# A change to a kernel

A Trainium2 kernel in raw Bass. Each change is traced through the code before it is run; then its result is given, and at the end why.

## The inputs

From the reference program:

~~~python
D_MODEL = 1024
BATCH = 1
SEQ = 512
DEPTH = 1
CHUNK = 64
HEAD_DIM = 64
N_HEADS_FOX = 8
N_HEADS_CHUNK = 8
WIDTH_FOX = N_HEADS_FOX * HEAD_DIM
WIDTH_CHUNK = N_HEADS_CHUNK * HEAD_DIM
LEFT_CHUNKS = 8
BAND_CHUNKS = LEFT_CHUNKS + 1
REL_CLIP = 128
Q_BLOCK = 128
D_FF = 2816
CONV_WIDTH = 3
LN_EPS = 1e-5
N_MOD = 6
PROJ_SIZES = (WIDTH_FOX, WIDTH_FOX, WIDTH_FOX, N_HEADS_FOX,
              WIDTH_CHUNK, WIDTH_CHUNK, WIDTH_CHUNK, D_MODEL, D_MODEL)
PROJ_COLS = sum(PROJ_SIZES)
N_META = 16
EPS = 1e-6
ATT_HEADS = 8
ATT_KV_HEADS = 2
ATT_HEAD_DIM = 64
WINDOW = 128
WINDOW_CHUNKS = WINDOW // CHUNK
GLA_HEADS = 4
GLA_DK = 64
GLA_DV = 128
GLA_GATE_RANK = 16
GLA_GATE_TEMP = 16.0
ATT_Q = ATT_HEADS * ATT_HEAD_DIM
ATT_KV = ATT_KV_HEADS * ATT_HEAD_DIM
GLA_QK = GLA_HEADS * GLA_DK
GLA_V = GLA_HEADS * GLA_DV
SPLITS = (ATT_Q, ATT_KV, ATT_KV, GLA_QK, GLA_QK, GLA_V, GLA_V, GLA_GATE_RANK, D_MODEL, D_MODEL)
_drawn_inputs = setup_inputs
def setup_inputs(seed=0):
    out = dict(first_inputs(seed))
    for name, value in second_inputs(seed + 1).items():
        if name != "x":
            out[name + "_2"] = value
    return out
def setup_inputs(seed=0):
    import zlib
    import numpy as np
    out = dict(_drawn_inputs(seed))
    spreads = {}
    factors = {'rel_bias': 4.532,
     'conv_b': 8.0,
     'b_ada': 5.327,
     'ln1_b': 4.207,
     'ln2_b': 4.463,
     'ffn1_norm_2': 5.965,
     'mix_norm_2': 4.459,
     'gla_gate_b_2': 4.647,
     'gla_out_norm_2': 23.419,
     'att_sinks_2': 64.0,
     'ffn2_norm_2': 21.76}
    for name, (base, spread) in spreads.items():
        noise = np.random.default_rng([zlib.crc32(name.encode()), seed]).standard_normal(out[name].shape)
        drawn = base * np.exp(spread * noise) if base else spread * noise
        out[name] = __import__('jax').numpy.asarray(drawn.astype(out[name].dtype))
    for name, factor in factors.items():
        out[name] = (out[name] * factor).astype(out[name].dtype)
    return out
~~~

## The kernel

This version passes the check below. Parts that the changes do not touch are left out, as marked.

~~~python
from contextlib import ExitStack
import concourse.bass as bass
from concourse import mybir
FP32 = mybir.dt.float32
F32R = mybir.dt.float32r
BF16 = mybir.dt.bfloat16
ACT = mybir.ActivationFunctionType
ALU = mybir.AluOpType
AX = mybir.AxisListType
P = 128
D = 1024
KT = D // P
SEQ = 512
META = 16
TOK = SEQ + META
HALF = TOK // 2
NB = SEQ // P
HEAD = 64
HEADS = 8
CHUNK = 64
D_FF = 2816
FT = D_FF // P
# ... lines 23 to 36 left out
WC = KT * 2 * P
# ... lines 38 to 46 left out
STAGES = [("first", [WC] * 2, 2), ("forget", [WF] * 2, 0), ("front", [WC] * 14, 14), ("merge1", [WC] * 8, 8),
# ... lines 48 to 50 left out
          ("up3", [WC] * FT, FT), ("down3", [WD] * 2 * KT, KT)]
FRONT = [("Q", 0, 2), ("K", 0, 4), ("V", 0, 0), ("Q", 1, 3), ("K", 1, 5), ("V", 1, 1),
         ("Q", 0, 8), ("K", 0, 10), ("V", 0, 6), ("Q", 1, 9), ("K", 1, 11), ("V", 1, 7),
         ("G", 0, 12), ("G", 1, 15), ("G", 2, 18), ("G", 3, 21)]
# ... lines 55 to 62 stand in the diff
TILE_MMS = KT * 3 * 2
BACK = [("low", 0, 0), ("Q", 0, 72), ("Q", 1, 73), ("KV", 0, 74), ("gq", 0, 75), ("gk", 0, 76), ("gv", 0, 77),
        ("gv", 1, 78), ("gr", 0, 79), ("gr", 1, 80), ("gate", 0, 81), ("gate", 1, 84), ("gate", 2, 87), ("gate", 3, 90)]
BATCH_OF = [0, 1, 2, 3, 5, 7, 9, 11, 13, 14, 15, 16, 17, 18]
# ... lines 67 to 83 left out
def slot_of(n, woven=WOVEN):
    done = 0
# ... lines 86 to 92 left out
        self.c, self.at, self.words, self.held, self.n = chunk, array_index, words, held, n_batches
def plan():
    stages, c, held, seen = {}, 0, [0, 0], {}
    for name, words, nb in STAGES:
# ... lines 97 to 103 left out
class At:
    def __init__(self, base, step=0, i=0):
        self.base, self.step, self.i = base, step, i
    def __add__(self, k):
        return At(self.base + k, self.step, self.i)
    @property
    def n(self):
        return self.step * self.i + self.base if self.step else self.base
    @property
    def half(self):
        return (self.step // 2) * self.i + self.base // 2 if self.step else self.base // 2
    @property
    def odd(self):
        return self.base % 2
def build_program(nc, wts, wfg, wlow, wdown, wada, cond, vecs, xT, metaT, gate_w, band_rel, cf, cb, cw, cs, out):
    st, words = plan()
    n_chunks = len(words)
    with ExitStack() as ctx:
        def sb(name, shape, dt, scope=ctx):
            return scope.enter_context(nc.sbuf_tensor(name, shape, dt))
        sems = {}
        def sem(name):
            if name not in sems:
                sems[name] = ctx.enter_context(nc.semaphore(name))
# ... lines 128 to 133 stand in the diff
            PT_lo = sb("PT_lo", [P, 2, NB, 2 * P], F32R, over)
        X = sb("X", [P, KT, TOK], FP32)
        H_hi = sb("H_hi", [P, KT, TOK], F32R)
        with ExitStack() as over:
            SQ = sb("SQ", [P, KT, TOK], FP32, over)
        H_lo = sb("H_lo", [P, KT, TOK], F32R)
        T = sb("T", [P, 3 * 2 * TOK], FP32)
        V = sb("V", [P, VEC_COLS], FP32)
        CF = sb("CF", [P, 3 * P], FP32)
        mod = sb("mod", [P, ADA], FP32)
        mod1 = sb("mod1", [P, ADA], FP32)
        inv_d = sb("inv_d", [P, P], FP32)
        eps_ln = sb("eps_ln", [P, 1], FP32)
# ... lines 147 to 154 left out
        BAND = T[:, 0:2 * D].rearrange("p (h c) -> p h c", h=HEADS)
# ... lines 156 to 159 left out
        ident, exch, tri = CF[:, 0:P], CF[:, P:2 * P], CF[:, 2 * P:3 * P]
# ... lines 161 to 163 left out
        with ExitStack() as over:
            N1 = sb("N1", [P, KT, TOK], FP32, over)
            N2 = sb("N2", [P, KT, TOK], FP32, over)
            DEV = sb("DEV", [P, TOK], FP32, over)
            INV = sb("INV", [P, TOK], FP32, over)
# ... lines 169 to 185 left out
            silu_c = sb("silu_c", [P, D], FP32, over)
# ... lines 187 to 202 left out
            ST = sb("ST", [HEAD, SEQ], FP32, over)
            BC = sb("BC", [P, 2, KT], FP32, over)
            BS = sb("BS", [P, 4], FP32, over)
            SC = sb("SC", [P, 8 + 4, NB], FP32, over)
        with ExitStack() as over:
            O2G_hi = sb("O2G_hi", [P, 4, SEQ], F32R, over)
            O2G_lo = sb("O2G_lo", [P, 4, SEQ], F32R, over)
            GB = sb("GB", [P, KT, SEQ], FP32, over)
# ... lines 211 to 216 left out
            GR = sb("GR", [P, GLA_HEADS, SEQ], FP32, over)
# ... lines 218 to 238 left out
        PS = ctx.enter_context(nc.psum_tensor("PS", [P, 8, 512], FP32))
        w_loaded = [sem("w_loaded0"), sem("w_loaded1")]
        w_hi, w_lo = sem("w_hi"), sem("w_lo")
# ... lines 242 to 265 left out
        def win_unit(t):
            pair, half, i = t // (2 * NB), t % 2, t % (2 * NB) // 2
# ... lines 268 to 282 left out
        def front_bank(k, m):
            return 2 * (k % 2) + m
# ... lines 285 to 291 left out
        PAIR_COUNTS = ({"mean": 1, "centred": KT, "squared": KT, "variance": 1, "deviation": 2, "scaled": 2 * KT},
                       {"rounded": KT, "done": KT})
        C_SQUARE, C_SPREAD, C_DEV1, C_INV1, C_SHIFT, C_VAR2, C_DEV2, C_INV2, C_MEAN, C_CROSS, C_VAR1, C_POWER = range(12)
        def turned():
# ... lines 296 to 301 stand in the diff
                self.gain, self.bias, self.to, self.src_ready = gain, bias, to, src_ready
            def sem(self, what):
                return sem(f"{self.family}_{what}")
            @property
            def family(self):
                return "late" if self.to == "late" else "norm"
# ... lines 308 to 315 stand in the diff
                    return self.sums if self.to == "late" else 0
                if (what == "scaled" and self.to in ("N", "late")) or (what == "rounded" and self.to not in ("H", "late")):
                    return 0
                return KT if what in ("centred", "squared", "scaled", "rounded", "done") else 1
            def reach(self, what, value):
                return self.sem(what), value + sum(m.count(what) for m in norms[:self.number] if m.family == self.family)
            def src(self, k):
                return X[:, k, self.at:self.at + self.tok]
            def centred(self, k):
                return N1[:, k, 0:self.tok] if self.center and self.number else self.src(k)
# ... lines 326 to 331 left out
            def spread(self, bank):
                return PS[:, bank:bank + 1, :] if self.tok == SEQ else PS[:, bank:bank + 2, 0:HALF]
# ... lines 334 to 352 left out
        LN_IN, LN_1, LN_MID, LN_2, RMS_1, RMS_MIX, RMS_2, RMS_OUT = norms
# ... lines 354 to 360 left out
        def kv_at(m, n):
            bank = 4 + 2 * m + (n - 1) % 2
            col = 3 if n == 0 else (n - 1) // 2
# ... lines 364 to 392 left out
        def walk(eng, split, s, n, per, body, after_first=None, ahead=False):
# ... lines 394 to 421 left out
        def _(sp):
            def load(src, c):
                if not (c.step == 0 and c.base < 2):
                    sp.wait_ge(w_lo, (c + -1).n)
                n = src.shape[-1]
                sp.dma_start(W_raw[:, c.odd, 0:n], src).then_inc(w_loaded[c.odd], 16)
            def pick(arr, n):
                return arr[bass.ds(n, 1)].rearrange("o p n -> (o p) n")
            def load_stage(name):
# ... lines 431 to 451 left out
                with sp.Fori(0, len(plain) // 2) as i:
                    for k in range(2):
                        load(pick(arr, 2 * i + (s.at + k)), At(s.c + k, 2, i))
            def load_ada(g):
# ... lines 456 to 472 stand in the diff
            for k in range(KT):
                sp.wait_ge(*RMS_OUT.reach("done", k + 1))
                sp.dma_start(out[:, k, :], N2[:, k, 0:SEQ]).then_inc(sem("stored"), 16)
            sp.wait_ge(sem("stored"), 16 * KT)
        @block.gpsimd
        def _(pool):
# ... lines 479 to 483 left out
            rows = bass.AP(tensor=band_rel.tensor, offset=0, ap=[[1, P], [3 * P, HEADS], [1, 2 * P]])
# ... lines 485 to 499 left out
        def _(pe):
            def mm(*a, **kw):
                return nc.tensor.matmul(*a, **kw)
            def chunk_ready(c):
                pe.wait_ge(w_lo, (c + 1).n)
# ... lines 505 to 508 left out
            def tile_ready(ready, k):
                if ready is not None:
                    pe.wait_ge(*ready(k))
            def normed(n):
                return lambda k: n.reach("done", k + 1)
            def merged(name):
                return lambda k: (sem("merged_lo"), MERGED[name] + k // 2 + 2 + (name == "merge2"))
            def feature_tile(outs, slot, off, stride, ks, act_hi, act_lo, start=True, stop=True, ready=None):
                for n, k in enumerate(ks):
                    tile_ready(ready, k)
                    a = off + n * stride
                    wh, wl = W_hi[:, slot, a:a + P], W_lo[:, slot, a:a + P]
# ... lines 521 to 569 left out
            def norm(n, after):
                for g in range(2):
                    if after[g]:
                        pe.wait_ge(psum_free[g], after[g])
                if n.center:
                    statistic(n, 4, n.src, lambda k: wait_src(pe, n, k), n.sem("mean"))
                statistic(n, 6, lambda k: SQ[:, k, 0:n.tok], lambda k: pe.wait_ge(*n.reach("squared", k + 1)), n.sem("variance"))
# ... lines 577 to 637 left out
            def front_project(s, k, ready=None):
# ... lines 639 to 641 left out
                if FRONT[k][0] == "V":
                    for blk in range(NB):
                        o = PS[:, front_bank(k, blk // 2), blk % 2 * 256:blk % 2 * 256 + 256]
                        tok0 = META + blk * P
                        for kt in range(KT):
                            wh, wl = (w[:, c.odd, kt * 2 * P:(kt + 1) * 2 * P] for w in (W_hi, W_lo))
                            xh, xl = H_hi[:, kt, tok0:tok0 + P], H_lo[:, kt, tok0:tok0 + P]
# ... lines 649 to 652 left out
                else:
                    for m in range(2):
                        for kt in range(KT):
# ... lines 656 to 658 left out
                            wh, wl = W_hi[:, c.odd, a:a + P], W_lo[:, c.odd, a:a + P]
                            xh, xl = H_hi[:, kt, META:TOK], H_lo[:, kt, META:TOK]
                            for n, (w, x) in enumerate(((wh, xh), (wh, xl), (wl, xh))):
                                yield
                                last = mm(PS[:, front_bank(k, m), :], w, x, start=kt == 0 and n == 0,
                                          stop=kt == KT - 1 and n == 2)
                last.then_inc(w_used, 1)
            def first_projections():
# ... lines 667 to 686 stand in the diff
            def win_scores(t):
                pair = [(score_bank(u), *win_unit(u)) for u in (t, t + 1)]
                i = pair[0][5]
# ... lines 690 to 704 left out
            def win_output(phase):
                for half in range(2):
# ... lines 707 to 710 left out
                    for n, (j, at, to, w) in enumerate(values):
                        for m, part in enumerate((PTW_hi, PTW_lo)):
                            last = mm(o[:, to:to + w], VW[:, j, half, :], part[:, half, at:at + w],
# ... lines 714 to 720 stand in the diff
                    last = mm(PS[:, 1, :], inv_d[:, :], LN_1.src(k), start=False, stop=k == KT - 1)
                last.then_inc(LN_1.sem("mean"), 1)
                pe.wait_ge(sem("pair_set"), 8)
                for k in range(KT):
                    pe.wait_ge(*LN_1.reach("centred", k + 1))
                    mm(PS[0:32, 3, :], SW[:, k, 0, :], N1[:, k, 0:SEQ], start=k == 0, stop=k == KT - 1)
# ... lines 727 to 738 stand in the diff
                    last.then_inc(sem("norm_spread"), 1)
            def pair_up():
                s = st["up1"]
                def tile(k, kt):
                    c, b = At(s.c + k), At(k)
                    for m in range(2):
                        a = kt * 2 * P + m * P
                        wh, wl = W_hi[:, c.odd, a:a + P], W_lo[:, c.odd, a:a + P]
                        xh, xl = H_hi[:, kt, META:TOK], H_lo[:, kt, META:TOK]
# ... lines 748 to 765 left out
            def column_norm(n, after):
                pe.wait_ge(sem("presummed"), PRESUMMED["down1"] + KT - 3)
                mm(PS[:, 1, :], inv_d[:, :], presum(), start=True, stop=False)
                for k in (KT - 2, KT - 1):
                    wait_src(pe, n, k)
                    last = mm(PS[:, 1, :], inv_d[:, :], n.src(k), start=False, stop=k == KT - 1)
# ... lines 772 to 791 stand in the diff
                pe.wait_ge(sem("presummed"), PRESUMMED["down3"] + KT - 2)
                pe.wait_ge(psum_free[0], st["down3"].held[0] + KT // 2)
                for blk in range(NB):
                    mm(PS[:, blk, 0:1], SQ[:, 0, blk * P:(blk + 1) * P], inv_d[:, 0:1], start=True, stop=False)
                pe.wait_ge(*n.reach("squared", KT))
                for blk in range(NB):
# ... lines 798 to 804 stand in the diff
                for o, (t0, tn) in n.outs(n.late_bank):
                    last = mm(o, inv_d[:, :], total[:, 0, t0:t0 + tn], start=True, stop=True)
                last.then_inc(n.sem("variance"), 1)
# ... lines 808 to 1050 left out
            def down(name, tok, held):
                s = st[name]
                with pe.Fori(0, KT // 2) as i:
                    for b2 in range(2):
                        b = At(b2, 2, i)
                        for half in range(2):
# ... lines 1057 to 1059 left out
                                group_free(s, b)
                            pe.wait_ge(sem("hidden_lo"), held + ((FH - 1) // 2 + 1 if half == 0 else FH))
                            ks = range(FH * half, FH * half + FH)
# ... lines 1063 to 1069 stand in the diff
                c = At(s.c + half)
                chunk_ready(c)
                last = feature_tile([(score_bank(1), (META, SEQ))], c.odd, 0, P, range(4 * half, 4 * half + 4),
                                    H_hi, H_lo, start=half == 0, stop=half == 1)
# ... lines 1074 to 1078 left out
            pe.wait_ge(sem("const_loaded"), 32)
# ... lines 1080 to 1115 left out
        def _(act):
            def activate(*a, **kw):
                return nc.scalar.activation(*a, **kw)
            def split(c, size):
                act.wait_ge(w_loaded[c.odd], (c.half + 1) * 16)
                if not (c.step == 0 and c.base < 2):
                    act.wait_ge(w_used, (c + -1).n)
                activate(W_hi[:, c.odd, 0:size], W_raw[:, c.odd, 0:size], ACT.Copy).then_inc(w_hi, 1)
# ... lines 1124 to 1129 left out
                activate(H_hi[:, k, n.at:n.at + n.tok], n.src(k), ACT.Copy, scale=n.gain(k)).then_inc(n.sem("rounded"), 1)
# ... lines 1131 to 1133 left out
                    activate(N1[:, k, 0:n.tok], n.src(k), ACT.Square).then_inc(n.sem("squared"), 1)
# ... lines 1135 to 1141 left out
                activate(square_tile(k), n.src(k), ACT.Square).then_inc(n.sem("squared"), 1)
# ... lines 1143 to 1145 left out
                         ).then_inc(n.sem("deviation"), 1)
            def norm(n, between=lambda: None, before_root=lambda: None, after_tile=lambda k: None):
                if n.center:
                    for k in range(KT):
                        act.wait_ge(*n.reach("centred", k + 1))
                        activate(SQ[:, k, 0:n.tok], n.centred(k), ACT.Square).then_inc(n.sem("squared"), 1)
                else:
                    for k in range(KT):
                        wait_src(act, n, k)
                        if n is RMS_1 and k == 0:
                            act.wait_ge(sem("meta_loaded"), 16)
                        activate(SQ[:, k, 0:n.tok], n.src(k), ACT.Square).then_inc(n.sem("squared"), 1)
                before_root()
                act.wait_ge(*n.reach("variance", 1))
                activate(halves(DEV[:, 0:n.tok], n.tok), n.spread(6), ACT.Sqrt, bias=(eps_ln if n.center else eps_rms)[:, :]
                         ).then_inc(n.sem("deviation"), 1)
                between()
                if n.to == "N":
                    return
                for k in range(KT):
                    act.wait_ge(*n.reach("scaled", k + 1))
                    dst = H_hi[:, k, n.at:n.at + n.tok] if n.to == "H" else n.src(k)
                    if n.bias is None:
                        ins = activate(dst, N2[:, k, 0:n.tok], ACT.Copy)
                    else:
                        ins = activate(dst, N2[:, k, 0:n.tok], ACT.Identity, bias=n.bias(k))
                    ins.then_inc(n.sem("rounded" if n.to == "H" else "done"), 1)
                    if k:
                        after_tile(k - 1)
                after_tile(KT - 1)
# ... lines 1176 to 1401 left out
            def up_first(name):
                s = st[name]
                def body(i, step, k):
# ... lines 1405 to 1411 left out
                    for m in range(2):
                        col = i * 2 + (k * FT + m)
                        activate((TA, TB)[k][:, m, 0:SEQ], PS[:, 4 * b.odd + 2 * m, :], ACT.Identity,
                                 bias=vec("conv_b", col), scale=vec("conv_w", col + 2 * 2 * FT)
# ... lines 1416 to 1420 left out
            def up_second(name, tok, n, squares_left):
# ... lines 1422 to 1426 left out
                def body(i, step, k):
# ... lines 1428 to 1430 left out
                    else:
                        act.wait_ge(sem("hidden_prod"), i + (HIDDEN[name] + 2))
                        activate(G_hi[:, bass.ds(i * 2, 2), 0:tok], TC[:, :, 0:tok], ACT.Copy).then_inc(sem("hidden_hi"), 1)
                walk(act, split, s, FH, 2, body, root)
            def column_norm(n, after_tile):
# ... lines 1436 to 1442 stand in the diff
                    activate(n.src(k), N2[:, k, 0:SEQ], ACT.Identity, bias=n.bias(k)).then_inc(n.sem("done"), 1)
# ... lines 1444 to 1449 stand in the diff
                    wait_src(act, n, k)
                    activate(SQ[:, k, 0:SEQ], n.src(k), ACT.Square).then_inc(n.sem("squared"), 1)
                act.wait_ge(*n.reach("variance", 1))
                activate(SC[:, C_DEV1, :], PS[:, 0:NB, 0], ACT.Sqrt, bias=eps_rms[:, :]).then_inc(n.sem("deviation"), 1)
            def pair_norm():
                one_, two = LN_1, LN_MID
# ... lines 1456 to 1464 stand in the diff
                    activate(one_.src(k), N2[:, k, 0:SEQ], ACT.Identity, bias=one_.bias(k))
                    act.wait_ge(*one_.reach("scaled", 2 * k + 2))
                    activate(H_hi[:, k, META:TOK], N1[:, k, 0:SEQ], ACT.Identity, bias=two.bias(k)).then_inc(two.sem("rounded"), 1)
            def scale_residual(name, n, per):
                s = st[name]
                def body(i, step, k):
                    if k == 0:
                        if name == "out1":
                            act.wait_ge(sem("x_again"), 16)
                        activate(X[:, bass.ds(i * (KT // n), KT // n), META:TOK], X[:, bass.ds(i * (KT // n), KT // n), META:TOK],
                                 ACT.Copy, scale=ALPHA).then_inc(sem(f"{name}_alpha"), 1)
                walk(act, split, s, n, per, body, ahead=name == "down1")
            def only_split(name, n, per):
                walk(act, split, st[name], n, per, lambda i, step, k: None)
# ... lines 1479 to 1487 stand in the diff
                ins = activate(PICK[at:at + HEADS, :], ident[0:HEADS, 0:HEADS], ACT.Copy)
            s = st["first"]
# ... lines 1490 to 1538 left out
        def _(dve):
            vector = nc.vector
            def split(c, size):
                dve.wait_ge(w_hi, (c + 1).n)
                vector.tensor_tensor(W_lo[:, c.odd, 0:size], W_raw[:, c.odd, 0:size],
                                     W_hi[:, c.odd, 0:size].bitcast(FP32), ALU.subtract).then_inc(w_lo, 1)
# ... lines 1545 to 1550 left out
                                            ).then_inc(n.sem("done"), 1)
# ... lines 1552 to 1560 left out
                vector.reciprocal(RS[:, 0:n.tok], RS[:, 0:n.tok]).then_inc(n.sem("inverse"), 1)
# ... lines 1562 to 1572 left out
                vector.reciprocal(RS[:, :], RS[:, :]).then_inc(n.sem("inverse"), 1)
                dve.wait_ge(*n.reach("inverse", 1))
            def leave(n, k):
                dve.wait_ge(*n.reach("rounded", k + 1))
                hi = H_hi[:, k, n.at:n.at + n.tok].bitcast(FP32)
                lo = H_lo[:, k, n.at:n.at + n.tok]
                if n.bias is None:
                    ins = vector.tensor_tensor(lo, N2[:, k, 0:n.tok], hi, ALU.subtract)
                else:
                    ins = vector.scalar_tensor_tensor(out=lo, in0=N2[:, k, 0:n.tok], scalar=n.bias(k), in1=hi,
                                                      op0=ALU.add, op1=ALU.subtract)
                ins.then_inc(n.sem("done"), 1)
            def norm(n, between=lambda: None, before_scale=lambda: None, after_tile=lambda k: None):
                if n.center:
                    dve.wait_ge(*n.reach("mean", 1))
                    for k in range(KT):
                        vector.tensor_tensor(halves(n.centred(k), n.tok), halves(n.src(k), n.tok), n.spread(4),
                                             ALU.subtract).then_inc(n.sem("centred"), 1)
                between()
                dve.wait_ge(*n.reach("deviation", 1))
                vector.reciprocal(INV[:, 0:n.tok], DEV[:, 0:n.tok]).then_inc(n.sem("inverse"), 1)
                before_scale()
                dve.wait_ge(*n.reach("inverse", 1))
                for k in range(KT):
                    vector.scalar_tensor_tensor(out=N2[:, k, 0:n.tok], in0=n.centred(k), scalar=n.gain(k),
                                                in1=INV[:, 0:n.tok], op0=ALU.mult, op1=ALU.mult
                                                ).then_inc(n.sem("done" if n.to == "N" else "scaled"), 1)
                    if n.to == "H" and k:
                        leave(n, k - 1)
                    if k >= 3:
                        after_tile(k - 3)
                for k in range(KT - 3, KT):
                    after_tile(k)
                if n.to == "H":
                    leave(n, KT - 1)
# ... lines 1608 to 1986 left out
            def add_to_presum(i, m):
                if isinstance(i, int) and i == 0:
                    if m == 1:
                        vector.tensor_tensor(presum(), LN_2.src(0), LN_2.src(1), ALU.add).then_inc(sem("presummed"), 1)
                elif not isinstance(i, int):
                    dve.wait_ge(sem("presummed"), i * 2 + (PRESUMMED["down1"] + m - 1))
                    x = X[:, bass.ds(i * 2 + m, 1), META:TOK].rearrange("p o t -> p (o t)")
                    vector.tensor_tensor(presum(), presum(), x, ALU.add).then_inc(sem("presummed"), 1)
            def out_squares():
                for k in range(1, KT - 1):
                    dve.wait_ge(*RMS_OUT.reach("squared", k + 1))
# ... lines 1998 to 2017 stand in the diff
                    if k >= 3:
                        after_tile(k - 3)
                for k in range(KT - 3, KT):
                    after_tile(k)
            def out_norm():
# ... lines 2023 to 2029 stand in the diff
            def set_done(ins, n):
                ins.then_inc(sem("pair_set"), 1)
# ... lines 2032 to 2049 left out
            def pair_residual():
# ... lines 2051 to 2053 left out
                for k in range(4):
# ... lines 2055 to 2061 left out
                    for m in range(2):
                        f = 2 * k + m
                        vector.scalar_tensor_tensor(out=n.src(f), in0=pview(At(k), m, SEQ)[:, 0, :], scalar=modv1("g1")(f),
                                                    in1=n.src(f), op0=ALU.mult, op1=ALU.add).then_inc(sem("residual"), 1)
                    dve.wait_ge(sem("residual"), 2 * k + 2)
                    dve.sem_inc(psum_free[k % 2], 1)
                    if k == 0:
# ... lines 2069 to 2075 stand in the diff
                dve.wait_ge(*one_.reach("mean", 1))
                for k in range(KT):
                    vector.tensor_tensor(N1[:, k, 0:SEQ], one_.src(k), PS[:, 1, :], ALU.subtract).then_inc(one_.sem("centred"), 1)
# ... lines 2079 to 2088 stand in the diff
                column(vector.tensor_tensor(c(C_SQUARE), c(C_MEAN), c(C_MEAN), ALU.mult), 2)
                column(vector.tensor_tensor(c(C_SPREAD), c(C_POWER), c(C_SQUARE), ALU.subtract), 3)
                dve.wait_ge(*one_.reach("deviation", 1))
# ... lines 2092 to 2096 left out
                dve.wait_ge(*one_.reach("deviation", 2))
                vector.reciprocal(c(C_INV2), c(C_DEV2)).then_inc(sem("norm_column"), 1)
                def low(k):
                    dve.wait_ge(*two.reach("rounded", k + 1))
                    vector.scalar_tensor_tensor(out=H_lo[:, k, META:TOK], in0=N1[:, k, 0:SEQ], scalar=two.bias(k),
                                                in1=H_hi[:, k, META:TOK].bitcast(FP32), op0=ALU.add, op1=ALU.subtract
# ... lines 2103 to 2120 stand in the diff
                low(KT - 1)
            def up_first(name):
                s = st[name]
                dve.sem_inc(sem("hidden_prod"), 1)
# ... lines 2125 to 2171 left out
            def take_first(*groups):
                for g in groups:
                    dve.wait_ge(sem(f"ada_ahead{g}"), 16)
                    for t in range(*ADA_GROUPS[g]):
                        dot(t, ada_ahead(t))
# ... lines 2177 to 2180 left out
            def first_modulation(g):
# ... lines 2182 to 2185 left out
                dve.wait_ge(sem("mod_first_sum"), g + 1)
                vector.tensor_scalar(first_mod(mod1, 1, g), first_mod(mod, 1, g), 1.0, None, ALU.add).then_inc(sem("mod_first"), 1)
# ... lines 2188 to 2217 stand in the diff
                                     ).then_inc(sem(done + "_sum"), 1)
                dve.wait_ge(sem(done + "_sum"), 1)
                vector.tensor_scalar(mod1[:, c0:c1], mod[:, c0:c1], 1.0, None, ALU.add).then_inc(sem(done), 1)
# ... lines 2221 to 2320 left out
    wts = []
# ... lines 2322 to 2335 left out
    ident = np.eye(P, dtype=np.float32)
# ... lines 2337 to 2342 left out
    reach = (kpos // CHUNK <= qpos // CHUNK) & (kpos // CHUNK >= qpos // CHUNK - 2)
# ... lines 2344 to 2378 left out
~~~

## The check

Each version is built for the chip and then run in the instruction-level simulator with its race detector on. The run must end, and the outputs must be finite and agree with the reference within bounds. A version can fail by a data race, a semaphore race, a deadlock, NaN or inf, wrong values, a read of memory that it has not written, or a refusal by the build. The simulator fills memory that was never written with NaN and refuses most reads of bytes that still belong to an earlier tile.

## Change 1, to the kernel above

~~~diff
--- before.py
+++ after.py
@@ -55,8 +55,10 @@
 LEAD = 3
 LAG = 2
 PAIR_LAG = 3
-PAIR_COLUMNS = 9
-PRESUMMED = {"out1": 0, "down1": 5, "down3": 10}
+PRESUMMED = {"in": 0, "out1": 4, "down1": 9, "down3": 14}
+TURNS = {"in": 0, "pair": 1, "two": 2}
+COLUMNS = {"in": 0, "pair": 3, "two": 12}
+SPREADS = {"in": 0, "pair": 1, "two": 4, "out": 5}
 UNITS = 2 * HEADS * NB
 STEPS = UNITS + 3
 WOVEN = [9] * 48 + [11] * 2 + [10] * 17
@@ -128,6 +130,8 @@
             return sems[name]
         W_raw = sb("W_raw", [P, 2, WC], FP32)
         W_hi = sb("W_hi", [P, 2, WC], F32R)
+        with ExitStack() as over:
+            W_first = sb("W_first", [P, 2, WC], FP32, over)
         W_lo = sb("W_lo", [P, 2, WC], F32R)
         with ExitStack() as over:
             PT_hi = sb("PT_hi", [P, 2, NB, 2 * P], F32R, over)
@@ -296,6 +300,10 @@
             return PS[:, 5, 0:NB * HEAD].rearrange("p (b h c) -> p h c b", h=2, c=32)[:, :, 0:2, :]
         def presum():
             return SQ[:, 0, 0:SEQ]
+        ST_IN = DEV[0:HEAD, 0:SEQ]
+        SC_IN = INV[:, 0:12 * NB].rearrange("p (c b) -> p c b", b=NB)
+        def first_step(k, what):
+            return 8 * (k // 4) + 4 * (what == "hi") + k % 4 + 1
         class Norm:
             def __init__(self, number, at, tok, center, gain, bias, to, src_ready):
                 self.number, self.at, self.tok, self.center = number, at, tok, center
@@ -308,8 +316,10 @@
             def count(self, what):
                 if self.number in (1, 2):
                     return PAIR_COUNTS[self.number - 1].get(what, 0)
-                if self.number == 3 and what == "inverse":
+                if self.number in (0, 3) and what == "inverse":
                     return 0
+                if self.number == 0 and what == "rounded":
+                    return 2 * KT
                 if what in ("mean", "centred") and not self.center:
                     return 0
                 if what == "added":
@@ -456,17 +466,15 @@
                 t0, t1 = ADA_GROUPS[g]
                 dst = A_low[:, t0:t1, :] if t0 < ADA_LOW else A_high[:, t0 - ADA_LOW:t1 - ADA_LOW, :]
                 sp.dma_start(dst, wada[t0:t1].rearrange("s p n -> p s n")).then_inc(sem(f"ada_ahead{g}"), 16)
-            sp.dma_start(silu_c[:, :], cond).then_inc(sem("cond_loaded"), 16)
-            load_ada(0)
             for h in range(2):
                 sp.dma_start(X[:, 4 * h:4 * h + 4, META:TOK], xT[:, 4 * h:4 * h + 4, :]).then_inc(sem(f"x_loaded{h}"), 16)
-            for g in range(1, 4):
+            sp.dma_start(silu_c[:, :], cond).then_inc(sem("cond_loaded"), 16)
+            for g in range(4):
                 load_ada(g)
-            load(pick(wts, FRONT[0][2]), At(0))
-            for g in range(4, 6):
-                load_ada(g)
-            load(pick(wts, FRONT[1][2]), At(1))
-            for g in range(6, 8):
+            for k in range(2):
+                sp.dma_start(W_first[:, k, :], pick(wts, FRONT[k][2])).then_inc(sem(f"first_loaded{k}"), 16)
+                sp.sem_inc(w_loaded[k], 16)
+            for g in range(4, 8):
                 load_ada(g)
             for name, _, _ in STAGES[1:]:
                 load_stage(name)
@@ -667,20 +675,16 @@
                 def tile(k, kt):
                     for m in range(2):
                         a = kt * 2 * P + m * P
-                        wh, wl = W_hi[:, k, a:a + P], W_lo[:, k, a:a + P]
-                        xh, xl = H_hi[:, kt, META:TOK], H_lo[:, kt, META:TOK]
-                        for n, (w, x) in enumerate(((wh, xh), (wh, xl), (wl, xh))):
-                            last = mm(PS[:, front_bank(k, m), :], w, x, start=kt == 0 and n == 0, stop=kt == KT - 1 and n == 2)
+                        last = mm(PS[:, front_bank(k, m), :], W_first[:, k, a:a + P], N2[:, kt, 0:SEQ], start=kt == 0, stop=kt == KT - 1)
                     return last
-                chunk_ready(At(0))
+                for k in range(2):
+                    pe.wait_ge(sem(f"first_loaded{k}"), 16)
                 for kt in range(KT + LAG):
                     if kt < KT:
-                        tile_ready(normed(LN_IN), kt)
+                        pe.wait_ge(*LN_IN.reach("rounded", first_step(kt, "tile")))
                         last = tile(0, kt)
                         if kt == KT - 1:
                             last.then_inc(w_used, 1)
-                    if kt == LAG:
-                        chunk_ready(At(1))
                     if kt >= LAG:
                         last = tile(1, kt - LAG)
                 last.then_inc(w_used, 1)
@@ -714,7 +718,7 @@
                                       start=False, stop=n == len(values) - 1 and m == 1)
                 last.then_inc(sem("att_pv"), 1)
             def pair_sums():
-                pe.wait_ge(sem("presummed"), 5)
+                pe.wait_ge(sem("presummed"), PRESUMMED["out1"] + 5)
                 mm(PS[:, 1, :], inv_d[:, :], N1[:, KT - 2, 0:SEQ], start=True, stop=False)
                 for k in (KT - 2, KT - 1):
                     wait_src(pe, LN_1, k)
@@ -727,12 +731,12 @@
                     pe.wait_ge(*LN_1.reach("squared", k + 1))
                     last = mm(PS[32:64, 3, :], SW[:, k, 1, :], SQ[:, k, 0:SEQ], start=k == 0, stop=k == KT - 1, skip_group_check=True)
                 last.then_inc(LN_1.sem("variance"), 1)
-                pe.wait_ge(sem("norm_rows"), 1)
+                pe.wait_ge(sem("norm_rows"), TURNS["pair"] + 1)
                 for blk in range(NB):
                     last = nc.tensor.transpose(PS[:, 5, blk * HEAD:(blk + 1) * HEAD], ST[:, blk * P:(blk + 1) * P], ident[0:HEAD, 0:HEAD])
                 last.then_inc(sem("norm_turned"), 1)
                 for bank, col, ready in ((7, C_INV1, 4), (1, C_SHIFT, 5), (3, C_INV2, 9)):
-                    pe.wait_ge(sem("norm_column"), ready)
+                    pe.wait_ge(sem("norm_column"), COLUMNS["pair"] + ready)
                     for blk in range(NB):
                         last = mm(PS[:, bank, blk * P:(blk + 1) * P], SC[:, col, blk:blk + 1].to_broadcast([P, P]), ident,
                                   start=True, stop=True)
@@ -772,20 +776,31 @@
                 last.then_inc(n.sem("mean"), 1)
                 for g in range(2):
                     pe.wait_ge(psum_free[g], after[g])
+                column_sums(n, "two", ST, SC)
+            def column_sums(n, where, rows, cols):
                 for k in range(KT):
                     pe.wait_ge(*n.reach("squared", k + 1))
                     r = 32 * (k % 2)
                     last = mm(PS[r:r + 32, 6, :], inv_d[:, 0:32], SQ[:, k, 0:SEQ], start=k < 2, stop=k >= KT - 2, skip_group_check=True)
                 last.then_inc(n.sem("variance"), 1)
-                pe.wait_ge(sem("norm_rows"), 2)
+                pe.wait_ge(sem("norm_rows"), TURNS[where] + 1)
                 for blk in range(NB):
-                    last = nc.tensor.transpose(PS[:, 5, blk * HEAD:(blk + 1) * HEAD], ST[:, blk * P:(blk + 1) * P], ident[0:HEAD, 0:HEAD])
+                    last = nc.tensor.transpose(PS[:, 5, blk * HEAD:(blk + 1) * HEAD], rows[:, blk * P:(blk + 1) * P], ident[0:HEAD, 0:HEAD])
                 last.then_inc(sem("norm_turned"), 1)
-                pe.wait_ge(sem("norm_column"), PAIR_COLUMNS + 3)
-                spread(C_INV1).then_inc(sem("norm_spread"), 1)
-            def spread(col):
+                pe.wait_ge(sem("norm_column"), COLUMNS[where] + 3)
+                spread(cols).then_inc(sem("norm_spread"), 1)
+            def first_norm():
+                n = LN_IN
+                for j in range(KT // 2):
+                    pe.wait_ge(sem("presummed"), PRESUMMED["in"] + j + 1)
+                    last = mm(PS[:, 4, :], inv_d[:, :], N2[:, j, 0:SEQ], start=j == 0, stop=j == KT // 2 - 1)
+                last.then_inc(n.sem("mean"), 1)
+                pe.wait_ge(sem("const_loaded"), 32)
+                column_sums(n, "in", ST_IN, SC_IN)
+            def spread(cols):
                 for blk in range(NB):
-                    last = mm(PS[:, 7, blk * P:(blk + 1) * P], SC[:, col, blk:blk + 1].to_broadcast([P, P]), ident, start=True, stop=True)
+                    last = mm(PS[:, 7, blk * P:(blk + 1) * P], cols[:, C_INV1, blk:blk + 1].to_broadcast([P, P]), ident,
+                              start=True, stop=True)
                 return last
             def out_norm():
                 n = RMS_OUT
@@ -798,7 +813,7 @@
                     last = mm(PS[:, blk, 0:1], SQ[:, KT - 1, blk * P:(blk + 1) * P], inv_d[:, 0:1], start=False, stop=True)
                 last.then_inc(n.sem("variance"), 1)
                 pe.wait_ge(*n.reach("inverse", 1))
-                spread(C_INV1).then_inc(sem("norm_spread"), 1)
+                spread(SC).then_inc(sem("norm_spread"), 1)
             def late_root(n):
                 pe.wait_ge(*n.reach("added", n.sums))
                 total = TA if n is RMS_MIX else N1
@@ -1063,7 +1078,7 @@
                             feature_tile(outs_of(b, 0, tok, 0), c.odd, 0, P, ks, G_hi, G_lo,
                                          start=half == 0, stop=half == 1).then_inc(w_used, 1)
             pe.wait_ge(sem("consts"), 1)
-            norm(LN_IN, (0, 0))
+            first_norm()
             first_projections()
             s = st["forget"]
             for half in range(2):
@@ -1436,7 +1451,7 @@
                 for k in range(KT):
                     act.wait_ge(*n.reach("centred", k + 1))
                     activate(SQ[:, k, 0:SEQ], n.centred(k), ACT.Square).then_inc(n.sem("squared"), 1)
-                act.wait_ge(sem("norm_column"), PAIR_COLUMNS + 2)
+                act.wait_ge(sem("norm_column"), COLUMNS["two"] + 2)
                 activate(SC[:, C_DEV1, :], SC[:, C_VAR1, :], ACT.Sqrt, bias=eps_ln[:, :]).then_inc(n.sem("deviation"), 1)
                 for k in range(KT):
                     act.wait_ge(*n.reach("scaled", k + 1))
@@ -1444,6 +1459,20 @@
                     if k:
                         after_tile(k - 1)
                 after_tile(KT - 1)
+            def first_norm():
+                n = LN_IN
+                for k in range(KT):
+                    act.wait_ge(*n.reach("centred", k + 1))
+                    activate(SQ[:, k, 0:SEQ], n.src(k), ACT.Square).then_inc(n.sem("squared"), 1)
+                act.wait_ge(sem("norm_column"), COLUMNS["in"] + 2)
+                activate(SC_IN[:, C_DEV1, :], SC_IN[:, C_VAR1, :], ACT.Sqrt, bias=eps_ln[:, :]).then_inc(n.sem("deviation"), 1)
+                for half in range(2):
+                    for k in range(4 * half, 4 * half + 4):
+                        act.wait_ge(*n.reach("scaled", k + 1))
+                        activate(N2[:, k, 0:SEQ], N2[:, k, 0:SEQ], ACT.Identity, bias=n.bias(k)).then_inc(n.sem("rounded"), 1)
+                    for k in range(4 * half, 4 * half + 4):
+                        act.wait_ge(*n.reach("rounded", first_step(k, "tile")))
+                        activate(H_hi[:, k, META:TOK], N2[:, k, 0:SEQ], ACT.Copy).then_inc(n.sem("rounded"), 1)
             def out_norm():
                 n = RMS_OUT
                 for k in range(KT):
@@ -1456,9 +1485,9 @@
                 for k in range(KT):
                     act.wait_ge(*one_.reach("centred", k + 1))
                     activate(SQ[:, k, 0:SEQ], N1[:, k, 0:SEQ], ACT.Square).then_inc(one_.sem("squared"), 1)
-                act.wait_ge(sem("norm_column"), 1)
+                act.wait_ge(sem("norm_column"), COLUMNS["pair"] + 1)
                 activate(SC[:, C_DEV1, :], SC[:, C_VAR1, :], ACT.Sqrt, bias=eps_ln[:, :]).then_inc(one_.sem("deviation"), 1)
-                act.wait_ge(sem("norm_column"), 8)
+                act.wait_ge(sem("norm_column"), COLUMNS["pair"] + 8)
                 activate(SC[:, C_DEV2, :], SC[:, C_VAR2, :], ACT.Sqrt, bias=BS[:, 3:4]).then_inc(one_.sem("deviation"), 1)
                 for k in range(KT):
                     act.wait_ge(*one_.reach("scaled", 2 * k + 1))
@@ -1479,9 +1508,8 @@
             act.wait_ge(sem("cond_loaded"), 16)
             activate(silu_c[:, :], silu_c[:, :], ACT.Silu).then_inc(sem("silu_c"), 1)
             act.wait_ge(sem("vec_loaded"), 16)
-            def second_split():
-                split(At(1), words[1])
-            norm(LN_IN, second_split, lambda: split(At(0), words[0]))
+            act.sem_inc(w_hi, 2)
+            first_norm()
             act.wait_ge(sem("const_loaded"), 32)
             act.wait_ge(sem("fox_zero"), 2)
             for at in range(0, P, 32):
@@ -1998,20 +2026,26 @@
                     if k > 1:
                         dve.wait_ge(sem("presummed"), PRESUMMED["down3"] + k - 1)
                     vector.tensor_tensor(SQ[:, 0, 0:SEQ], SQ[:, 0, 0:SEQ], SQ[:, k, 0:SEQ], ALU.add).then_inc(sem("presummed"), 1)
+            def column_rows(n, rows):
+                dve.wait_ge(*n.reach("variance", 1))
+                vector.tensor_copy(rows[:, :], PS[0:HEAD, 6, :]).then_inc(sem("norm_rows"), 1)
+            def column_total(where, cols):
+                dve.wait_ge(sem("norm_turned"), TURNS[where] + 1)
+                vector.tensor_copy(cols[:, C_MEAN:C_POWER + 1, :].rearrange("p (h c) b -> p h c b", h=2), turned()
+                                   ).then_inc(sem("norm_column"), 1)
+                dve.wait_ge(sem("norm_column"), COLUMNS[where] + 1)
+                vector.tensor_tensor(cols[:, C_VAR1, :], cols[:, C_VAR1, :], cols[:, C_MEAN, :], ALU.add).then_inc(sem("norm_column"), 1)
+            def column_inverse(n, cols):
+                dve.wait_ge(*n.reach("deviation", 1))
+                vector.reciprocal(cols[:, C_INV1, :], cols[:, C_DEV1, :]).then_inc(sem("norm_column"), 1)
             def column_norm(n, after_tile):
                 dve.wait_ge(*n.reach("mean", 1))
                 for k in range(KT):
                     vector.tensor_tensor(n.centred(k), n.src(k), PS[:, 1, :], ALU.subtract).then_inc(n.sem("centred"), 1)
-                dve.wait_ge(*n.reach("variance", 1))
-                vector.tensor_copy(ST[:, :], PS[0:HEAD, 6, :]).then_inc(sem("norm_rows"), 1)
-                dve.wait_ge(sem("norm_turned"), 2)
-                vector.tensor_copy(SC[:, C_MEAN:C_POWER + 1, :].rearrange("p (h c) b -> p h c b", h=2), turned()
-                                   ).then_inc(sem("norm_column"), 1)
-                dve.wait_ge(sem("norm_column"), PAIR_COLUMNS + 1)
-                vector.tensor_tensor(SC[:, C_VAR1, :], SC[:, C_VAR1, :], SC[:, C_MEAN, :], ALU.add).then_inc(sem("norm_column"), 1)
-                dve.wait_ge(*n.reach("deviation", 1))
-                vector.reciprocal(SC[:, C_INV1, :], SC[:, C_DEV1, :]).then_inc(sem("norm_column"), 1)
-                dve.wait_ge(sem("norm_spread"), 4)
+                column_rows(n, ST)
+                column_total("two", SC)
+                column_inverse(n, SC)
+                dve.wait_ge(sem("norm_spread"), SPREADS["two"] + 1)
                 for k in range(KT):
                     vector.scalar_tensor_tensor(out=N2[:, k, 0:SEQ], in0=n.centred(k), scalar=n.gain(k), in1=PS[:, 7, :],
                                                 op0=ALU.mult, op1=ALU.mult).then_inc(n.sem("scaled"), 1)
@@ -2023,7 +2057,7 @@
                 n = RMS_OUT
                 dve.wait_ge(*n.reach("deviation", 1))
                 vector.reciprocal(SC[:, C_INV1, :], SC[:, C_DEV1, :]).then_inc(n.sem("inverse"), 1)
-                dve.wait_ge(sem("norm_spread"), 5)
+                dve.wait_ge(sem("norm_spread"), SPREADS["out"] + 1)
                 for k in range(KT):
                     vector.scalar_tensor_tensor(out=N2[:, k, 0:SEQ], in0=n.src(k), scalar=n.gain(k), in1=PS[:, 7, :],
                                                 op0=ALU.mult, op1=ALU.mult).then_inc(n.sem("done"), 1)
@@ -2069,7 +2103,7 @@
                         vector.tensor_tensor(total, n.src(0), n.src(1), ALU.add).then_inc(sem("presummed"), 1)
                     elif k < 3:
                         for f in (2 * k, 2 * k + 1):
-                            dve.wait_ge(sem("presummed"), f - 1)
+                            dve.wait_ge(sem("presummed"), PRESUMMED["out1"] + f - 1)
                             vector.tensor_tensor(total, total, n.src(f), ALU.add).then_inc(sem("presummed"), 1)
             def pair_norm():
                 one_, two = LN_1, LN_MID
@@ -2079,10 +2113,10 @@
                 split(At(st["up1"].c + 1), WC)
                 dve.wait_ge(*one_.reach("variance", 1))
                 vector.tensor_copy(ST[:, :], PS[0:HEAD, 3, :]).then_inc(sem("norm_rows"), 1)
-                dve.wait_ge(sem("norm_turned"), 1)
+                dve.wait_ge(sem("norm_turned"), TURNS["pair"] + 1)
                 def column(ins, n):
                     ins.then_inc(sem("norm_column"), 1)
-                    dve.wait_ge(sem("norm_column"), n)
+                    dve.wait_ge(sem("norm_column"), COLUMNS["pair"] + n)
                 def c(i):
                     return SC[:, i, :]
                 column(vector.tensor_copy(SC[:, C_MEAN:C_POWER + 1, :].rearrange("p (h c) b -> p h c b", h=2), turned()), 1)
@@ -2103,18 +2137,18 @@
                                                 ).then_inc(two.sem("done"), 1)
                 for k in range(KT):
                     if k == 0:
-                        dve.wait_ge(sem("norm_spread"), 1)
+                        dve.wait_ge(sem("norm_spread"), SPREADS["pair"] + 1)
                     vector.scalar_tensor_tensor(out=N2[:, k, 0:SEQ], in0=N1[:, k, 0:SEQ], scalar=one_.gain(k), in1=PS[:, 7, :],
                                                 op0=ALU.mult, op1=ALU.mult).then_inc(one_.sem("scaled"), 1)
                     if k == 0:
-                        dve.wait_ge(sem("norm_spread"), 2)
+                        dve.wait_ge(sem("norm_spread"), SPREADS["pair"] + 2)
                     if k:
                         low(k - 1)
                     dve.wait_ge(*one_.reach("scaled", 2 * k + 1))
                     vector.scalar_tensor_tensor(out=N1[:, k, 0:SEQ], in0=N2[:, k, 0:SEQ], scalar=BC[:, 0, k:k + 1], in1=PS[:, 1, :],
                                                 op0=ALU.add, op1=ALU.subtract).then_inc(sem("shifted"), 1)
                     if k == 0:
-                        dve.wait_ge(sem("norm_spread"), 3)
+                        dve.wait_ge(sem("norm_spread"), SPREADS["pair"] + 3)
                     dve.wait_ge(sem("shifted"), k + 1)
                     vector.scalar_tensor_tensor(out=N1[:, k, 0:SEQ], in0=N1[:, k, 0:SEQ], scalar=two.gain(k), in1=PS[:, 3, :],
                                                 op0=ALU.mult, op1=ALU.mult).then_inc(one_.sem("scaled"), 1)
@@ -2188,30 +2222,34 @@
                 dve.wait_ge(sem("mod_first"), g + 1)
             def first_norm():
                 n = LN_IN
-                dve.wait_ge(sem("silu_c"), 1)
-                take_first(0, 1, 2)
+                dve.sem_inc(w_lo, 2)
+                for j in range(KT // 2):
+                    dve.wait_ge(sem(f"x_loaded{j // 2}"), 16)
+                    vector.tensor_tensor(N2[:, j, 0:SEQ], n.src(2 * j), n.src(2 * j + 1), ALU.add).then_inc(sem("presummed"), 1)
                 dve.wait_ge(*n.reach("mean", 1))
                 for k in range(KT):
                     vector.tensor_tensor(n.src(k), n.src(k), PS[:, 4, :], ALU.subtract).then_inc(n.sem("centred"), 1)
+                dve.wait_ge(sem("silu_c"), 1)
+                take_first(0)
+                column_rows(n, ST_IN)
+                take_first(1)
+                column_total("in", SC_IN)
+                take_first(2)
+                column_inverse(n, SC_IN)
                 take_first(3)
                 dve.wait_ge(sem("vec_loaded"), 16)
                 first_modulation(0)
-                split(At(0), words[0])
-                dve.wait_ge(*n.reach("deviation", 1))
-                vector.reciprocal(INV[:, 0:SEQ], DEV[:, 0:SEQ]).then_inc(n.sem("inverse"), 1)
-                dve.wait_ge(*n.reach("inverse", 1))
+                dve.wait_ge(sem("norm_spread"), SPREADS["in"] + 1)
                 for k in range(KT):
-                    if k == 2:
-                        split(At(1), words[1])
                     if k == 4:
                         take_first(4, 5, 6, 7)
                         first_modulation(1)
-                    vector.scalar_tensor_tensor(out=N2[:, k, 0:SEQ], in0=n.centred(k), scalar=n.gain(k), in1=INV[:, 0:SEQ],
+                    vector.scalar_tensor_tensor(out=N2[:, k, 0:SEQ], in0=n.centred(k), scalar=n.gain(k), in1=PS[:, 7, :],
                                                 op0=ALU.mult, op1=ALU.mult).then_inc(n.sem("scaled"), 1)
-                    if k not in (0, 4):
-                        leave(n, k - 1)
-                    if k in (3, KT - 1):
-                        leave(n, k)
+                for k in range(KT):
+                    dve.wait_ge(*n.reach("rounded", first_step(k, "hi")))
+                    vector.tensor_tensor(H_lo[:, k, META:TOK], N2[:, k, 0:SEQ], H_hi[:, k, META:TOK].bitcast(FP32), ALU.subtract
+                                         ).then_inc(n.sem("done"), 1)
             def modulation(c0, c1, done):
                 dve.wait_ge(sem("ada_used"), c1)
                 vector.tensor_tensor(mod[:, c0:c1], mod[:, c0:c1], vec("b_ada", c0, c1 - c0), ALU.add
~~~

### Trace

1. Diff in order.
- Constants: `PRESUMMED` shifts by 4; new `TURNS`, `COLUMNS`, `SPREADS` replace literals.
- `W_first` [P, 2, WC] FP32 is opened in a closed scope just before `W_lo`, so it shares `W_lo`'s bytes.
- `ST_IN` lies in `DEV`, `SC_IN` in `INV`; `first_step` numbers the `rounded` steps.
- `count`: LN_IN has no `inverse` and 16 `rounded`.
- SP: X loads come first; `W_first` DMAs on `first_loaded0/1`; `sem_inc` of `w_loaded`.
- PE `first_projections`: one FP32 matmul per (m, kt) into banks 0-3.
- PE `column_sums`, `first_norm`, `spread(cols)`: banks 4-7.
- ACT `first_norm` and `sem_inc(w_hi, 2)`.
- DVE `column_*` helpers and `first_norm`; later norms only get renumbered waits.

2. Weight handshakes. Chunks 0 and 1 are no longer split. SP does `sp.sem_inc(w_loaded[k], 16)`, ACT `act.sem_inc(w_hi, 2)`, DVE `dve.sem_inc(w_lo, 2)`.
For chunk 2, SP waits `w_lo` >= 1 and its DMA takes `w_loaded[0]` from 16 to 32. ACT waits (1+1)*16 = 32 and `w_used` >= 1; DVE waits `w_hi` >= 3, and PE `w_lo` >= 3. For chunk 3 the values are 32 on `w_loaded[1]`, `w_used` >= 2, `w_hi` >= 4. Each threshold still needs the real split or DMA, so no early pass exists. The Trainium skill's DMA page advises a DMA semaphore that is 0 at first DMA use; `w_loaded[k]` is 16 then. The arithmetic remains monotone and 32 needs the full DMA, so the wait is not ambiguous.

3. Can `W_lo` overwrite `W_first` under the matmuls? `W_lo` slot 0 is first written by the split of chunk 2, behind `w_hi` 3, behind `w_used` >= 1. That increment rides on `tile(0, 7)`, the last reader of `W_first[:, 0]`. Slot 1 follows `w_used` 2 on `tile(1, 7)`. Closed by `act.wait_ge(w_used, (c + -1).n)`.
W_first is written in full: both loads carry 2048 words per partition, and PE waits 16 on both semaphores.

4. Mean. DVE j = 0, 1 waits `x_loaded0`, adding tiles 0+1 and 2+3; j = 2, 3 waits `x_loaded1`. `presummed` runs 1..4 and PE waits j+1 with start at j = 0, stop at j = 3, in bank 4. DVE waits `mean` before subtracting in X, and before later rewriting N2, which PE has read. Closed.

5. Variance. ACT squares tile k after `centred` k+1; PE sums even k into rows 0-31 and odd k into rows 32-63 of bank 6, with start for k = 0, 1 in separate quadrants. DVE copies 64 rows to `DEV[0:64, 0:512]`, `norm_rows` 1; PE waits `TURNS["in"]`+1 = 1 and transposes to bank 5, 4*64 columns. `turned()` gives 2x2xNB values, matching `C_MEAN`..`C_POWER` = 8..11; VAR1 (10) gains MEAN (8). Then `norm_column` goes 1, 2, ACT waits 2, the reciprocal makes 3, PE waits 3. `SC_IN` has 12*4 = 48 columns, inside `INV`. `ident` is covered by the new `const_loaded` 32. `eps_ln` is ordered through PE's `consts` wait.

6. Do later counts agree? `norm_rows` and `norm_turned`: 1, 2, 3 for in, pair, two, as TURNS asks. `norm_column`: 3, then 9 to 12, then 15. `norm_spread`: 1, then 2..4, then 5, then 6; out waits 5+1. `presummed`: 4 in, then out1's 1+2+2 = 5 to 9, down1 from 9 to 14. `pair_sums` waits 4+5 = 9. All agree. `inverse` drops by one and LN_IN no longer increments it. `rounded` from LN_IN is 8 + 8 = 16 as counted.

7. Tile steps. ACT emits tiles 0-3 (1..4), hi 0-3 (5..8), tiles 4-7 (9..12), hi 4-7 (13..16). `first_step(4, "tile")` = 9, `first_step(7, "hi")` = 16. PE at kt = 4 waits 9; `tile(1, 2)` there needs an older value. ACT's hi phase waits its own tile increment, which closes the same-engine read-after-write. DVE emits all eight `scaled` without waiting for ACT, so there is no cycle. `first_modulation(1)` precedes scaled 5, so gains and biases of tiles 4-7 are written first.

8. Operands. An FP32 stationary [128, 128] and moving [128, 512] into one bank matches the existing `inv_d` matmuls in kind. Banks 0-3 belong to PE while DVE reads bank 7; different banks do not collide. The product drops the hi/lo split, which costs no accuracy.

9. H_lo shares bytes with SQ. DVE writes `H_lo` after `rounded`, itself behind `variance`, after PE's last SQ read. Closed. PE no longer waits for `done`: who protects the forget projection? `chunk_ready(c)` with c = 2 needs the DVE split. The wait on `w_used` >= 1 in ACT's split does not cover the H_lo writes by itself; the helper `first_norm` must precede the split on DVE's strict FIFO queue. The call order is in left-out lines.

10. New readers of N2. `tile(1, 6)` and `tile(1, 7)` read N2 after `w_used` reached 1, and DVE's H_lo pass may also still read it. Previously `done` preceded every projection, so a drain of bank 0 that wrote bytes shared with N2 was safe. N1, N2, DEV and INV live in a closed scope, so some later buffer shares them. Which buffer, and what its first writer waits for, stands in left-out lines; no printed line shows a collision.

11. Early N2 writes against the ada loads: `load_ada` carries no wait. N2 is now written before groups 0-3 are taken, earlier than formerly. LN_IN's `centred` avoids N1 (`if self.center and self.number`), so N1 is not touched here. A_low's place is not printed, and nothing printed puts it on N2.

12. Weighing. Counters, aliases in print, phases and operands close; no deadlock or wrong value appears. The riskiest new access is the N2 read by `tile(1, 7)` against reuse of those bytes; no printed line shows a writer that reaches them early, while the W_first reuse is closed by `act.wait_ge(w_used, (c + -1).n)`. The forecast is a pass, with a data race as the main alternative.

Verdict before the run: it passes the check (chance of passing: 66 in 100).

### Result

The version passed the check.

## Why change 1 passed

A near version failed with a semaphore race:

~~~text
SemaphoreRace: PE (I-519) waits for semaphore $100 w_loaded0 >= 16, which can be met by SP (I-59) (incremented it to 16) and also by SP (I-66) (incremented it to 32): on hardware the wait may pass after either.
~~~

From that version to this one:

~~~diff
--- before.py
+++ after.py
@@ -473,5 +473,6 @@
                 load_ada(g)
             for k in range(2):
-                sp.dma_start(W_first[:, k, :], pick(wts, FRONT[k][2])).then_inc(w_loaded[k], 16)
+                sp.dma_start(W_first[:, k, :], pick(wts, FRONT[k][2])).then_inc(sem(f"first_loaded{k}"), 16)
+                sp.sem_inc(w_loaded[k], 16)
             for g in range(4, 8):
                 load_ada(g)
@@ -678,5 +679,5 @@
                     return last
                 for k in range(2):
-                    pe.wait_ge(w_loaded[k], 16)
+                    pe.wait_ge(sem(f"first_loaded{k}"), 16)
                 for kt in range(KT + LAG):
                     if kt < KT:
~~~

The easiest place to break is the handshake for the two unsplit chunks. `load` holds the chunk 2 DMA only by `sp.wait_ge(w_lo, (c + -1).n)`, that is `w_lo` >= 1. DVE now runs `dve.sem_inc(w_lo, 2)` at the start of its `first_norm`, so that wait no longer proves that anyone has consumed the first weights.

In the near version the `W_first` DMA raised `w_loaded[k]` itself and PE waited `w_loaded[k]` >= 16. The message names both increments: SP I-59 to 16 and SP I-66 to 32. I-66 is likely the chunk 2 load. Nothing ordered it after PE I-519 or after the increment of I-59, so either could meet the wait. The rule is that an increment which a wait did not count, but which can also help to meet it, must be ordered after the wait or after the increments that the wait counted. The DMA page of the Trainium skill gives the reason on the chip: two DMAs in flight on one semaphore can mix their partial counts.

Here PE waits `sem(f"first_loaded{k}")`, which one DMA raises once. `sp.sem_inc(w_loaded[k], 16)` keeps the old numbering. ACT's 32 on `w_loaded` then needs the whole chunk 2 or 3 DMA. The chunk 4 DMA waits `w_lo` >= 3, which comes only after the split of chunk 2. That page also asks for a semaphore at 0 at first DMA use, while `w_loaded[k]` starts at 16; not run on a chip.

The trace in hindsight. The forecast was right. Step 2 decided it: its thresholds 32, `w_used` 1 and 2, `w_hi` 3 and 4 recount correctly. It noted `w_lo` >= 1 for chunk 2 but not that `dve.sem_inc(w_lo, 2)` meets it at once, which is why `first_loaded0/1` are separate here; step 3 only says PE waits on them.

One sentence of step 2 is false: "Each threshold still needs the real split or DMA, so no early pass exists." The chunk 2 wait `w_lo` >= 1, which step 2 lists, is met by the bare `dve.sem_inc(w_lo, 2)` with no split done, and so is chunk 3's `w_lo` >= 2. The early load does no harm in this version, because it writes `W_raw` while the first weights lie in `W_first`, and PE's wait is on `first_loaded0/1`. Step 10 omits `tile(1, 5)`, which is also issued after the `w_used` increment, at kt = 7.

Steps 9, 10 and 11 rested on left-out lines: the call order on DVE, who reuses N2's bytes, and where `A_low` lies. The simulator run reports no race on any of them.

To carry over. When a change satisfies a buffer handshake with bare `sem_inc` calls, check whether the next DMA on the same semaphore is still held until the earlier wait has passed or until the increments that the wait counts have been made; if it is held by neither, hold it so or give that wait a semaphore that only its own DMA raises, as here.
